# A change to a kernel

A Trainium2 kernel in Tile. Each change is traced through the code before it is run; then its result is given, and at the end why.

## The inputs

From the reference program:

~~~python
D_MODEL = 1024
BATCH = 1
SEQ = 2048
DEPTH = 1
N_MIXERS = 2
N_HEADS = 16
HEAD_DIM = D_MODEL // N_HEADS
KV_LATENT = D_MODEL // 4
IDX_HEADS = 8
IDX_DIM = 64
TOPK_MAX = 256
Q_BLOCK = 128
POOL_WINDOWS = (2, 4, 8, 16)
POOL_GROUPS = len(POOL_WINDOWS)
POOL_GROUP_DIM = D_MODEL // POOL_GROUPS
D_FF = -(-(8 * D_MODEL) // (3 * 256)) * 256
Q_COLS = N_HEADS * HEAD_DIM
QIDX_COLS = IDX_HEADS * IDX_DIM
A_IN_DIM = Q_COLS + KV_LATENT + QIDX_COLS + IDX_DIM + IDX_HEADS
N_A_LAYERS = (DEPTH + N_MIXERS - 1) // N_MIXERS
N_B_LAYERS = DEPTH // N_MIXERS
DEEPNORM_ALPHA = (2 * DEPTH) ** 0.25
DEEPNORM_BETA = (8 * DEPTH) ** -0.25
LN_EPS = 1e-5
RMS_EPS = 1e-6
kernel_name = 'hybrid_dsa_pool_deepnorm'
_drawn_inputs = setup_inputs
def setup_inputs(seed: int = 0) -> dict:
    key = jax.random.key(seed)
    ks = jax.random.split(key, 17)
    nrm = jax.random.normal
    f32 = jnp.float32
    d = D_MODEL
    return {
        'x': nrm(ks[0], (BATCH, SEQ, d), f32),
        'a_w_in': nrm(ks[1], (N_A_LAYERS, d, A_IN_DIM), f32) * d ** -0.5,
        'a_w_uk': nrm(ks[2], (N_A_LAYERS, N_HEADS, KV_LATENT, HEAD_DIM), f32) * KV_LATENT ** -0.5,
        'a_w_uv': nrm(ks[3], (N_A_LAYERS, N_HEADS, KV_LATENT, HEAD_DIM), f32) * KV_LATENT ** -0.5,
        'a_kv_norm_g': 1.0 + 0.02 * nrm(ks[4], (N_A_LAYERS, KV_LATENT), f32),
        'a_w_o': nrm(ks[5], (N_A_LAYERS, Q_COLS, d), f32) * (Q_COLS ** -0.5) * DEEPNORM_BETA,
        'b_w_in': nrm(ks[6], (N_B_LAYERS, d, d), f32) * d ** -0.5,
        'b_w_grp': nrm(ks[7], (N_B_LAYERS, POOL_GROUPS, POOL_GROUP_DIM, POOL_GROUP_DIM), f32) * POOL_GROUP_DIM ** -0.5,
        'b_scale': 1.0 + 0.1 * nrm(ks[8], (N_B_LAYERS, d), f32),
        'b_w_o': nrm(ks[9], (N_B_LAYERS, d, d), f32) * (d ** -0.5) * DEEPNORM_BETA,
        'f_w_gu': nrm(ks[10], (DEPTH, d, 2 * D_FF), f32) * d ** -0.5,
        'f_w_down': nrm(ks[11], (DEPTH, D_FF, d), f32) * (D_FF ** -0.5) * DEEPNORM_BETA,
        'ln_mix_g': 1.0 + 0.02 * nrm(ks[12], (DEPTH, d), f32),
        'ln_mix_b': 0.02 * nrm(ks[13], (DEPTH, d), f32),
        'ln_ffn_g': 1.0 + 0.02 * nrm(ks[14], (DEPTH, d), f32),
        'ln_ffn_b': 0.02 * nrm(ks[15], (DEPTH, d), f32),
    }
def setup_inputs(seed=0):
    import zlib
    import numpy as np
    out = dict(_drawn_inputs(seed))
    spreads = {}
    factors = {'a_kv_norm_g': 8.0,
     'ln_mix_g': 2.771,
     'ln_ffn_g': 8.252,
     'ln_ffn_b': 8.229,
     'ln_mix_b': 6.164}
    for name, (base, spread) in spreads.items():
        noise = np.random.default_rng([zlib.crc32(name.encode()), seed]).standard_normal(out[name].shape)
        drawn = base * np.exp(spread * noise) if base else spread * noise
        out[name] = jnp.asarray(drawn.astype(out[name].dtype))
    for name, factor in factors.items():
        out[name] = (out[name] * factor).astype(out[name].dtype)
    return out
~~~

## The kernel

This version passes the check below. Parts that the changes do not touch are left out, as marked.

~~~python
import math
from contextlib import ExitStack
import numpy as np
import concourse.bass as bass
import concourse.tile as tile
from concourse import mybir
from concourse.masks import make_identity
F32 = mybir.dt.float32
F32R = mybir.dt.float32r
F16 = mybir.dt.float16
BF16 = mybir.dt.bfloat16
I32 = mybir.dt.int32
U16 = mybir.dt.uint16
AF = mybir.ActivationFunctionType
ALU = mybir.AluOpType
AX = mybir.AxisListType
PSUM = bass.MemoryType.PSUM
DRAM = bass.MemoryType.DRAM
P = 128
D = 1024
T = 2048
KT = D // P
H = 16
HD = 64
NPAIR = H // 2
C = 256
IH = 8
TOPK = 256
DFF = 2816
NFF = DFF // P
NB = T // P
QUART = 512
NQUART = T // QUART
BPQ = QUART // P
ALPHA = 2.0 ** 0.25
NEG = -1.0e30
OFF_Q, OFF_C, OFF_QI, OFF_KI, OFF_WI = 0, 1024, 1280, 1792, 1856
WCOLS = 1056
XB = 8
ORDER = [("w", 0), ("i", 0), ("h", 0), ("i", 1), ("i", 2), ("i", 3), ("h", 3), ("h", 2), ("h", 1)]
BITS = {0: [(2, 3)], 1: [(4, 5), (6, 7)], 2: [(8, 9), (10, 11)], 3: [(12, 13), (14, 15)]}
SIGNS = {0: [], 1: [], 2: [], 3: []}
def chunks(n):
    assert n <= 1024 and n != 640
    return [(0, n)] if n <= 512 else [(0, 512), (512, n - 512)]
def wide(n):
    if n == 640:
        c = 384
    elif n <= 1024:
        return [(0, n)]
    else:
        c = {1152: 768, 1280: 768, 1408: 896, 1536: 768, 1664: 768, 1792: 896}.get(n, 1024)
    return [(0, c), (c, n - c)]
def trunk(tc, x, w_in, w_uk, w_uv, kv_g, w_o, w_gu, w_down, lm_g, lm_b, lf_g, lf_b, out, stop=99):
    nc = tc.nc
    store = nc.scalar
    es = ExitStack()
    cst = es.enter_context(tc.tile_pool(name="cst", bufs=1))
    dram = es.enter_context(tc.tile_pool(name="dram", bufs=1, space=DRAM))
    class Banks:
        def __init__(self, name, **tags):
            self.tags = tags
            self.name = name
        def __enter__(self):
            self.cm = tc.tile_pool(name=self.name, bufs=1, space=PSUM, reuse_waits="tile")
            self.pool = self.cm.__enter__()
            return self
        def __exit__(self, *a):
            return self.cm.__exit__(*a)
        def __call__(self, tag):
            n, w = self.tags[tag]
            return self.pool.tile([P, 512 * w], F32, name=tag, tag=tag, bufs=n)
    ident = cst.tile([P, P], F32, name="ident")
    make_identity(nc, ident)
    phalf = cst.tile([P, 1], F32, name="phalf")
    nc.vector.memset(phalf, -0.5)
    one = cst.tile([P, 1], F32, name="one")
    nc.vector.memset(one, 1.0)
    qis = dram.tile([2, IH * HD, T], F32, name="qis")
    qs = dram.tile([NPAIR, 2, P, T], F32, name="qs")
    ks = dram.tile([NPAIR, 2, P, T], F32, name="ks")
    vs = dram.tile([T, D], F32, name="vs")
    os_ = dram.tile([NPAIR, 2, P, T], F32, name="os_")
    hs = dram.tile([T, D], F32, name="hs")
    wkv = dram.tile([4, 2, P, D], F32, name="wkv")
    xs = dram.tile([NQUART, KT, 2, P, QUART], F32, name="xs")
    def f(ap):
        return ap.bitcast(F32)
    def split_lo(lo, src, hi, eng=None):
        (eng or nc.vector).tensor_tensor(out=lo, in0=src, in1=f(hi), op=ALU.subtract)
    def rsqrt_small(pool, var, eps, scale, tag):
        v, y, t, z = (pool.tile([P, 1], F32, name=tag + c, tag=tag + c, bufs=3) for c in "vytz")
        nc.vector.tensor_scalar(out=v, in0=var, scalar1=scale, scalar2=eps, op0=ALU.mult, op1=ALU.add)
        nc.gpsimd.tensor_tensor(out=y, in0=v, in1=phalf, op=ALU.pow)
        nc.vector.tensor_tensor(out=t, in0=y, in1=y, op=ALU.mult)
        nc.vector.tensor_tensor(out=t, in0=t, in1=v, op=ALU.mult)
        nc.vector.tensor_scalar(out=t, in0=t, scalar1=-0.5, scalar2=1.5, op0=ALU.mult, op1=ALU.add)
        nc.vector.tensor_tensor(out=z, in0=t, in1=y, op=ALU.mult)
        return z
    def wview(t, dims):
        n = int(np.prod(dims))
        pat = {2: "p (a b) -> p a b", 3: "p (a b c) -> p a b c"}[len(dims)]
        return t[:, :n].rearrange(pat, **dict(zip("abc", dims)))
    def load_split(pool, tag, dims, loads, nraw=2, nsp=2, cols=WCOLS):
        raw = pool.tile([P, cols], F32, name=tag + "raw", tag=tag + "raw", bufs=nraw)
        hi = pool.tile([P, cols], F32R, name=tag + "hi", tag=tag + "hi", bufs=nsp)
        lo = pool.tile([P, cols], F32R, name=tag + "lo", tag=tag + "lo", bufs=nsp)
        n = int(np.prod(dims))
        for fn, src in loads:
            nc.sync.dma_start(out=fn(wview(raw, dims)), in_=src)
        nc.gpsimd.tensor_scalar(out=hi[:, :n], in0=raw[:, :n], scalar1=1.0, scalar2=1.0, op0=ALU.mult, op1=ALU.mult)
        split_lo(lo[:, :n], raw[:, :n], hi[:, :n], nc.gpsimd)
        return wview(hi, dims), wview(lo, dims)
    def transposed(pool, bk, tag, src, t0, bufs, natbufs=2, spill=None):
        his, los = [], []
        for kt in range(KT):
            xn = pool.tile([P, BPQ, P], F32, name=tag + "n", tag=tag + "n", bufs=natbufs)
            nc.sync.dma_start(out=xn, in_=src[t0:t0 + QUART, kt * P:(kt + 1) * P].rearrange("(a p) c -> p a c", p=P))
            tp = bk("tp")
            for a in range(BPQ):
                nc.tensor.transpose(tp[:, a * P:(a + 1) * P], xn[:, a, :], ident)
            hi = pool.tile([P, QUART], F32R, name=tag + "h", tag=tag + "h", bufs=bufs)
            lo = pool.tile([P, QUART], F32R, name=tag + "l", tag=tag + "l", bufs=bufs)
            nc.scalar.copy(hi, tp)
            split_lo(lo, tp, hi)
            if spill is not None:
                store.dma_start(out=spill[kt, 0], in_=f(hi))
                store.dma_start(out=spill[kt, 1], in_=f(lo))
            his.append(hi)
            los.append(lo)
        return his, los
    def reloaded(pool, tag, src, bufs):
        his, los = [], []
        for kt in range(KT):
            hi = pool.tile([P, QUART], F32R, name=tag + "h", tag=tag + "h", bufs=bufs)
            lo = pool.tile([P, QUART], F32R, name=tag + "l", tag=tag + "l", bufs=bufs)
            nc.sync.dma_start(out=f(hi), in_=src[kt, 0])
            nc.sync.dma_start(out=f(lo), in_=src[kt, 1])
            his.append(hi)
            los.append(lo)
        return his, los
    def mm3(o, terms):
        n = len(terms)
        for i, (lh, ll, rh, rl) in enumerate(terms):
            nc.tensor.matmul(o, lhsT=lh, rhs=rh, start=(i == 0), stop=False)
            nc.tensor.matmul(o, lhsT=lh, rhs=rl, start=False, stop=False)
            nc.tensor.matmul(o, lhsT=ll, rhs=rh, start=False, stop=(i == n - 1))
    w3 = w_in.rearrange("(kt p) c -> p kt c", p=P)
    def kv_weights(pp):
        for i, w in enumerate((w_uk, w_uv)):
            u3 = w.rearrange("h (kt p) d -> p kt h d", p=P)
            for g in range(2):
                wh, wl = load_split(pp, "w", (2, 8, HD), [(lambda v, k=k: v[:, k], u3[:, k, 8 * g:8 * g + 8, :]) for k in range(2)])
                store.dma_start(out=wkv[2 * i + g, 0], in_=f(wh).rearrange("p a b c -> p (a b c)"))
                store.dma_start(out=wkv[2 * i + g, 1], in_=f(wl).rearrange("p a b c -> p (a b c)"))
    def kv_load(pp, i):
        hi = pp.tile([P, WCOLS], F32R, name="whi", tag="whi", bufs=2)
        lo = pp.tile([P, WCOLS], F32R, name="wlo", tag="wlo", bufs=2)
        nc.sync.dma_start(out=f(hi)[:, :D], in_=wkv[i, 0])
        nc.sync.dma_start(out=f(lo)[:, :D], in_=wkv[i, 1])
        return wview(hi, (2, 8, HD)), wview(lo, (2, 8, HD))
    def evac(pp, o, scale, dst, tok):
        hi = pp.tile([P, QUART], F32R, name="evh", tag="evh", bufs=2)
        lo = pp.tile([P, QUART], F32R, name="evl", tag="evl", bufs=2)
        if scale == 1.0:
            nc.scalar.copy(hi, o)
            split_lo(lo, o, hi)
        else:
            nc.scalar.activation(hi, o, AF.Copy, scale=scale)
            nc.vector.scalar_tensor_tensor(lo, o, scale, f(hi), op0=ALU.mult, op1=ALU.subtract)
        store.dma_start(out=dst[0, :, tok], in_=f(hi))
        store.dma_start(out=dst[1, :, tok], in_=f(lo))
    def proj_tile(pp, bk, xx, loads):
        xh, xl = xx
        wh, wl = load_split(pp, "w", (KT, P), loads)
        o = bk("mm")
        mm3(o, [(wh[:, k, :], wl[:, k, :], xh[k], xl[k]) for k in range(KT)])
        return o
    def index_part(pp, bk, st, t):
        t0 = t * QUART
        tok = slice(t0, t0 + QUART)
        xx = transposed(pp, bk, "x", x, t0, XB, spill=xs[t] if t in (1, 2) else None)
        xh, xl = xx
        kst = st["kst"]
        kc = w3[:, :, OFF_KI:OFF_KI + HD]
        o = proj_tile(pp, bk, xx, [(lambda v: v[:, :, 0:HD], kc), (lambda v: v[:, :, HD:P], kc)])
        kh = pp.tile([P, QUART], F32R, name="kh", tag="evh", bufs=2)
        nc.scalar.copy(kh, o)
        nc.vector.tensor_copy(kst[0:HD, tok], f(kh)[0:HD])
        split_lo(kst[HD:P, tok], o[HD:P], kh[HD:P])
        for j in range(IH // 2):
            c0 = OFF_QI + j * P
            o = proj_tile(pp, bk, xx, [(lambda v: v, w3[:, :, c0:c0 + P])])
            evac(pp, o, 0.125, qis[:, j * P:(j + 1) * P], tok)
        halves = [load_split(pp, "w", (4, C + IH), [
            (lambda v: v[:, :, 0:C], w3[:, hf * 4:hf * 4 + 4, OFF_C:OFF_C + C]),
            (lambda v: v[:, :, C:C + IH], w3[:, hf * 4:hf * 4 + 4, OFF_WI:OFF_WI + IH])]) for hf in range(2)]
        cth = pp.tile([P, 2, QUART], F32R, name="cth")
        ctl = pp.tile([P, 2, QUART], F32R, name="ctl")
        st["ct"] = cth, ctl
        for a in range(BPQ):
            sl = slice(a * P, (a + 1) * P)
            cb = bk("mm")
            mm3(cb[:, :C + IH], [(xh[k][:, sl], xl[k][:, sl], halves[k // 4][0][:, k % 4, :], halves[k // 4][1][:, k % 4, :]) for k in range(KT)])
            wi = st["wi"][t * BPQ + a]
            nc.vector.tensor_scalar(out=wi, in0=cb[:, C:C + IH], scalar1=float(np.float32(IH ** -0.5)), scalar2=None, op0=ALU.mult)
            sq = pp.tile([P, C], F32, name="sq", tag="cn", bufs=2)
            ss = pp.tile([P, 1], F32, name="ss", tag="ss", bufs=4)
            nc.scalar.activation(sq, cb[:, :C], AF.Square, accum_out=ss)
            rs = rsqrt_small(pp, ss, 1e-6, 1.0 / C, "rms")
            cn = pp.tile([P, C], F32, name="cn", tag="cn", bufs=2)
            nc.vector.scalar_tensor_tensor(cn, cb[:, :C], rs, st["gb"], op0=ALU.mult, op1=ALU.mult)
            tp = bk("tp")
            for k in range(2):
                nc.tensor.transpose(tp[:, k * P:(k + 1) * P], cn[:, k * P:(k + 1) * P], ident)
            tv = tp[:, :2 * P].rearrange("p (k q) -> p k q", k=2)
            nc.scalar.copy(cth[:, :, sl], tv)
            split_lo(ctl[:, :, sl], tv, cth[:, :, sl])
        return xx
    def scores(pp, bk, st, b):
        q0 = b * P
        wi = st["wi"][b]
        for h in range(IH):
            if h % 4 == 0:
                qd = pp.tile([P, 2, 4, P], F32R, name="qd", tag="qd", bufs=2)
                for e in range(2):
                    for c in range(2):
                        nc.sync.dma_start(out=f(qd)[e * HD:(e + 1) * HD, c],
                                          in_=qis[c, h * HD:(h + 4) * HD, q0:q0 + P].rearrange("(h d) t -> d h t", d=HD))
            for (w0, wn) in wide((b + 1) * P):
                o = bk("sc")
                for (s0, n) in chunks(wn):
                    for c in range(2):
                        nc.tensor.matmul(o[:, s0:s0 + n], lhsT=qd[:, c, h % 4, :], rhs=st["kst"][:, w0 + s0:w0 + s0 + n], start=(c == 0), stop=(c == 1))
                rl = pp.tile([P, 1024], F32, name="rl", tag="rl", bufs=2)
                nc.scalar.activation(rl[:, :wn], o[:, :wn], AF.Relu)
                sv = S[b][:, w0:w0 + wn]
                if h == 0:
                    nc.vector.tensor_scalar(out=sv, in0=rl[:, :wn], scalar1=wi[:, 0:1], scalar2=None, op0=ALU.mult)
                else:
                    nc.vector.scalar_tensor_tensor(sv, rl[:, :wn], wi[:, h:h + 1], sv, op0=ALU.mult, op1=ALU.add)
        dg = S[b][:, q0:q0 + P]
        nc.gpsimd.affine_select(out=dg, in_=dg, pattern=[[-1, P]], compare_op=ALU.is_ge, fill=NEG, base=0, channel_multiplier=1)
    def heads_part(pp, bk, st, t, xx):
        t0 = t * QUART
        tok = slice(t0, t0 + QUART)
        if xx is None:
            xx = reloaded(pp, "x", xs[t], XB)
        for j in range(NPAIR):
            o = proj_tile(pp, bk, xx, [(lambda v: v, w3[:, :, j * P:(j + 1) * P])])
            evac(pp, o, 0.125, qs[j], tok)
    def kv_part(pp, bk, st, t):
        t0 = t * QUART
        tok = slice(t0, t0 + QUART)
        cth, ctl = st["ct"]
        for g in range(2):
            wh, wl = kv_load(pp, g)
            for jj in range(4):
                o = bk("mm")
                w2 = slice(2 * jj, 2 * jj + 2)
                mm3(o, [(wh[:, k, w2, :], wl[:, k, w2, :], cth[:, k, :], ctl[:, k, :]) for k in range(2)])
                evac(pp, o, 1.0, ks[4 * g + jj], tok)
        for g in range(2):
            wh, wl = kv_load(pp, 2 + g)
            for a in range(BPQ):
                sl = slice(a * P, (a + 1) * P)
                o = bk("mm")
                mm3(o, [(cth[:, k, sl], ctl[:, k, sl], wh[:, k, :, :], wl[:, k, :, :]) for k in range(2)])
                ve = pp.tile([P, 512], F32, name="ve", tag="evl", bufs=2)
                nc.scalar.copy(ve, o)
                store.dma_start(out=vs[t0 + a * P:t0 + (a + 1) * P, g * 512:(g + 1) * 512], in_=ve)
    def small(tk, tag, dt=F32, m=1, bufs=2):
        return tk.tile([P, m], dt, name=tag, tag=tag, bufs=bufs)
    def col(t, i):
        return t[:, i:i + 1]
    def topk_bits(tk, grp):
        n = len(grp)
        u = []
        for b in grp:
            L = (b + 1) * P
            v = tk.tile([P, T], BF16, name="v16", tag="v16", bufs=4)
            nc.scalar.copy(v[:, :L], S[b].bitcast(BF16).rearrange("p (l two) -> p l two", two=2)[:, :, 1])
            u.append(v)
        cnt = small(tk, "cnt", m=n)
        ft = tk.tile([P, T], F32, name="ft", tag="ft", bufs=1)
        def count(data, thr):
            for i, b in enumerate(grp):
                L = (b + 1) * P
                nc.vector.tensor_scalar(out=ft.bitcast(data[i].dtype)[:, :L], in0=data[i][:, :L], scalar1=col(thr, i), scalar2=None,
                                        op0=ALU.is_ge, op1=ALU.add, accum_out=col(cnt, i))
        cand, gb_, fc, base, top, ex, scl, inv = (small(tk, k, I32, n) for k in ("cand", "gbit", "fc", "base", "top", "ex", "scl", "inv"))
        zero, exf, cf, gf, thr = (small(tk, k, F32, n) for k in ("zero", "exf", "cf", "gf", "thr"))
        nc.vector.memset(zero, 0.0)
        count(u, zero)
        nc.vector.tensor_scalar(out=gb_, in0=cnt, scalar1=float(TOPK), scalar2=-1.0, op0=ALU.is_lt, op1=ALU.mult)
        nc.vector.tensor_scalar(out=cand, in0=gb_, scalar1=-65536, scalar2=1 << 30, op0=ALU.bitwise_and, op1=ALU.bitwise_xor)
        for bit in range(30, 15, -1):
            count(u, cand.bitcast(F32))
            nc.vector.tensor_scalar(out=gb_, in0=cnt, scalar1=float(TOPK), scalar2=float(1 << bit), op0=ALU.is_lt, op1=ALU.mult)
            nxt = (1 << (bit - 1)) if bit > 16 else 0
            nc.vector.scalar_tensor_tensor(cand, gb_, nxt, cand, op0=ALU.bitwise_xor, op1=ALU.bitwise_xor)
        nc.vector.tensor_scalar(out=fc, in0=cand, scalar1=31, scalar2=65535, op0=ALU.arith_shift_right, op1=ALU.bitwise_and)
        nc.vector.tensor_tensor(out=base, in0=cand, in1=fc, op=ALU.bitwise_or)
        nc.vector.tensor_scalar(out=top, in0=base, scalar1=65535, scalar2=None, op0=ALU.bitwise_xor)
        nc.vector.tensor_scalar(out=ex, in0=cand, scalar1=0x7f800000, scalar2=None, op0=ALU.bitwise_and)
        nc.vector.tensor_scalar(out=exf, in0=ex, scalar1=-1.0, scalar2=float(277 << 23), op0=ALU.mult, op1=ALU.add)
        nc.vector.tensor_scalar(out=scl, in0=exf, scalar1=float(253 << 23), scalar2=None, op0=ALU.min)
        nc.vector.tensor_scalar(out=inv, in0=scl, scalar1=-1.0, scalar2=float(254 << 23), op0=ALU.mult, op1=ALU.add)
        basef, sclf, invf, topf = (t.bitcast(F32) for t in (base, scl, inv, top))
        lo = []
        for i, b in enumerate(grp):
            L = (b + 1) * P
            nc.vector.tensor_scalar(out=ft[:, :L], in0=S[b], scalar1=col(basef, i), scalar2=col(topf, i), op0=ALU.max, op1=ALU.min)
            v = tk.tile([P, T], U16, name="u16", tag="v16", bufs=4)
            nc.vector.tensor_scalar(out=v[:, :L], in0=ft[:, :L], scalar1=col(basef, i), scalar2=col(sclf, i), op0=ALU.subtract, op1=ALU.mult)
            lo.append(v)
        nc.vector.memset(cf, 32768.0)
        for bit in range(15, -1, -1):
            count(lo, cf)
            nc.vector.tensor_scalar(out=gf, in0=cnt, scalar1=float(TOPK), scalar2=-float(1 << bit), op0=ALU.is_lt, op1=ALU.mult)
            nxt = float(1 << (bit - 1)) if bit > 0 else 0.0
            nc.vector.scalar_tensor_tensor(cf, gf, nxt, cf, op0=ALU.add, op1=ALU.add)
        nc.vector.tensor_tensor(out=thr, in0=cf, in1=invf, op=ALU.mult)
        nc.vector.tensor_tensor(out=thr, in0=thr, in1=basef, op=ALU.add)
        for i, b in enumerate(grp):
            select(tk, b, col(thr, i), ft)
    def topk_signs(tk, b):
        L = (b + 1) * P
        ps_ = tk.tile([P, T], BF16, name="sj", tag="v16", bufs=4)
        sm, g = small(tk, "ssum", bufs=4), small(tk, "sg", I32, bufs=4)
        nf = small(tk, "nf", I32, bufs=4)
        def signs(bias):
            nc.scalar.activation(ps_[:, :L], S[b], AF.Sign, bias=bias, accum_out=sm)
        lim = float(2 * TOPK - 1 - L)
        signs(0.0)
        nc.vector.tensor_scalar(out=g, in0=sm, scalar1=lim, scalar2=-1.0, op0=ALU.is_lt, op1=ALU.mult)
        nc.vector.tensor_scalar(out=nf, in0=g, scalar1=-(1 << 30), scalar2=None, op0=ALU.bitwise_xor)
        for bit in range(30, -1, -1):
            signs(nf.bitcast(F32))
            nc.vector.tensor_scalar(out=g, in0=sm, scalar1=lim, scalar2=float(1 << bit), op0=ALU.is_lt, op1=ALU.mult)
            nxt = (1 << (bit - 1)) if bit > 0 else 0
            nc.vector.scalar_tensor_tensor(nf, g, nxt, nf, op0=ALU.bitwise_xor, op1=ALU.bitwise_xor)
        ft = tk.tile([P, T], F32, name="ft", tag="ft", bufs=1)
        fb, sgn, lo, hi, lo2, thr = (small(tk, "t" + k, I32) for k in ("fb", "sgn", "lo", "hi", "lo2", "thr"))
        cnt, dg, lo1, c1, nc_ = (small(tk, "t" + k) for k in ("cnt", "dg", "lo1", "c1", "nc"))
        nc.vector.tensor_scalar(out=fb, in0=nf, scalar1=-(1 << 31), scalar2=None, op0=ALU.bitwise_xor)
        nc.vector.tensor_scalar(out=ft[:, :L], in0=S[b], scalar1=fb.bitcast(F32), scalar2=None, op0=ALU.is_gt, op1=ALU.add, accum_out=cnt)
        nc.vector.tensor_scalar(out=sgn, in0=fb, scalar1=31, scalar2=None, op0=ALU.arith_shift_right)
        nc.vector.tensor_scalar(out=dg, in0=sgn, scalar1=2.0, scalar2=1.0, op0=ALU.mult, op1=ALU.add)
        nc.vector.scalar_tensor_tensor(dg, cnt, float(TOPK), dg, op0=ALU.is_ge, op1=ALU.mult)
        nc.vector.tensor_scalar(out=lo, in0=fb, scalar1=65535, scalar2=None, op0=ALU.bitwise_and)
        nc.vector.tensor_scalar(out=hi, in0=fb, scalar1=-65536, scalar2=None, op0=ALU.bitwise_and)
        nc.vector.tensor_tensor(out=lo1, in0=lo, in1=dg, op=ALU.add)
        nc.vector.tensor_scalar(out=c1, in0=lo1, scalar1=65536.0, scalar2=None, op0=ALU.is_ge)
        nc.vector.scalar_tensor_tensor(nc_, lo1, 0.0, c1, op0=ALU.is_lt, op1=ALU.subtract)
        nc.vector.scalar_tensor_tensor(hi, nc_, -65536.0, hi, op0=ALU.mult, op1=ALU.add)
        nc.vector.tensor_copy(lo2, lo1)
        nc.vector.tensor_scalar(out=lo2, in0=lo2, scalar1=65535, scalar2=None, op0=ALU.bitwise_and)
        nc.vector.tensor_tensor(out=thr, in0=hi, in1=lo2, op=ALU.bitwise_or)
        select(tk, b, thr.bitcast(F32), ft)
    def select(tk, b, thr, ft):
        L = (b + 1) * P
        nthr, sgn, neq, r = (small(tk, "s" + k) for k in ("nthr", "sgn", "neq", "r"))
        nc.vector.tensor_scalar(out=nthr, in0=thr, scalar1=-1.0, scalar2=None, op0=ALU.mult)
        s = tk.tile([P, T], BF16, name="s", tag="v16", bufs=4)
        u = tk.tile([P, T], BF16, name="u", tag="v16", bufs=4)
        nc.scalar.activation(s[:, :L], S[b], AF.Sign, bias=nthr, accum_out=sgn)
        nc.scalar.activation(u[:, :L], s[:, :L], AF.Square, accum_out=neq)
        nc.vector.tensor_tensor(out=r, in0=sgn, in1=neq, op=ALU.add)
        nc.vector.tensor_scalar(out=r, in0=r, scalar1=0.5, scalar2=-float(TOPK), op0=ALU.mult, op1=ALU.add)
        nc.vector.tensor_tensor_scan(ft[:, :L], one.broadcast_to([P, L]), u[:, :L], r, op0=ALU.add, op1=ALU.subtract)
        nc.vector.scalar_tensor_tensor(ft[:, :L], s[:, :L], 4096.0, ft[:, :L], op0=ALU.mult, op1=ALU.subtract)
        o0 = T - P - b * P
        nc.vector.scalar_tensor_tensor(S[b], ft[:, :L], 1.0e30, kd[:, o0:o0 + L], op0=ALU.mult, op1=ALU.min)
    class later:
        def __enter__(self):
            self.p = tc.cur_priority
            tc.cur_priority = self.p + 1000000
        def __exit__(self, *a):
            tc.cur_priority = self.p
    def attention(ap, bk, qlo, nk, nsm):
        part = max(w for b in range(qlo // P, nk // P) for _, w in wide((b + 1) * P))
        for j in range(NPAIR):
            kk = []
            for e in range(2):
                kt_ = ap.tile([P, nk], F32R, name="kk", tag="kk", bufs=4)
                for c in range(2):
                    nc.sync.dma_start(out=f(kt_)[c * HD:(c + 1) * HD], in_=ks[j, c, e * HD:(e + 1) * HD, 0:nk])
                kk.append(kt_)
            vv = ap.tile([P, nk // P, P], F32, name="vv", tag="vv", bufs=2)
            nc.sync.dma_start(out=vv, in_=vs[0:nk, j * P:(j + 1) * P].rearrange("(a p) c -> p a c", p=P))
            for g in range((nk - qlo) // 256):
                q0 = qlo + g * 256
                b0 = q0 // P
                pr = {}
                rsum = [ap.tile([P, 2], F32, name="rsum", tag="rsum", bufs=4) for _ in range(2)]
                for e in range(2):
                    slope = float(np.float32(2.0 ** (-8.0 * (2 * j + e + 1) / H)))
                    qd = ap.tile([P, 2, 256], F32R, name="aqd", tag="aqd", bufs=4)
                    for r in range(2):
                        nc.sync.dma_start(out=f(qd)[r * HD:(r + 1) * HD], in_=qs[j, :, e * HD:(e + 1) * HD, q0:q0 + 256].rearrange("c d t -> d c t"))
                    for i in range(2):
                        b = b0 + i
                        L = (b + 1) * P
                        mx = ap.tile([P, 2], F32, name="mx", tag="mx", bufs=4)
                        su = ap.tile([P, 2], F32, name="su", tag="su", bufs=4)
                        nm = ap.tile([P, 1], F32, name="nm", tag="nm", bufs=4)
                        ws = wide(L)
                        pr[e, i] = []
                        for wi_, (w0, wn) in enumerate(ws):
                            bh = ap.tile([P, part], F32, name="bh", tag="bh", bufs=3)
                            nc.gpsimd.tensor_scalar(out=bh[:, :wn], in0=S[b][:, w0:w0 + wn], scalar1=slope, scalar2=1.0, op0=ALU.mult, op1=ALU.mult)
                            sm = ap.tile([P, part], F32, name="sm", tag="sm", bufs=nsm)
                            pr[e, i].append((w0, wn, sm))
                            o = bk("mm")
                            for (s0, n) in chunks(wn):
                                for c in range(2):
                                    nc.tensor.matmul(o[:, s0:s0 + n], lhsT=qd[:, c, i * P:(i + 1) * P], rhs=kk[e][:, w0 + s0:w0 + s0 + n], start=(c == 0), stop=(c == 1))
                            nc.vector.tensor_tensor_reduce(out=sm[:, :wn], in0=o[:, :wn], in1=bh[:, :wn], scale=1.0, scalar=-3.0e38,
                                                           op0=ALU.add, op1=ALU.max, accum_out=col(mx, wi_))
                        nc.vector.tensor_reduce(out=nm, in_=mx[:, :len(ws)], axis=AX.X, op=ALU.max, negate=True)
                        for wi_, (w0, wn, sm) in enumerate(pr[e, i]):
                            nc.scalar.activation(sm[:, :wn], sm[:, :wn], AF.Exp, bias=nm, accum_out=col(su, wi_))
                        if len(ws) == 2:
                            nc.vector.tensor_tensor(out=col(su, 0), in0=col(su, 0), in1=col(su, 1), op=ALU.add)
                        nc.vector.reciprocal(col(rsum[i], e), col(su, 0))
                def prob(e, i, kb):
                    for (w0, wn, sm) in pr[e, i]:
                        if w0 <= kb * P < w0 + wn:
                            return sm[:, kb * P - w0:(kb + 1) * P - w0]
                ob = bk("oc")
                for kb2 in range(0, b0 + 2, 2):
                    for e in range(2):
                        tp = bk("tp")
                        last = kb2 == b0
                        for k in range(2):
                            for i in range(2):
                                if last and k == 1 and i == 0:
                                    continue
                                at = (k * 2 + i) * P
                                nc.tensor.transpose(tp[:, at:at + P], prob(e, i, kb2 + k), ident)
                        pt = ap.tile([P, 512], F32, name="pt", tag="pt", bufs=6)
                        if last:
                            nc.any.tensor_copy(pt[:, 0:256], tp[:, 0:256])
                            nc.any.tensor_copy(pt[:, 384:512], tp[:, 384:512])
                        else:
                            nc.any.tensor_copy(pt, tp)
                        for k in range(2):
                            kb = kb2 + k
                            lo_ = P if (last and k == 1) else 0
                            nc.tensor.matmul(ob[e * HD:(e + 1) * HD, lo_:256], lhsT=vv[:, kb, e * HD:(e + 1) * HD],
                                             rhs=pt[:, k * 256 + lo_:(k + 1) * 256], start=(kb == 0), stop=(kb == b0 + 1))
                rb = bk("tp")
                for i in range(2):
                    rr = ap.tile([P, 2, HD], F32, name="rr", tag="rr", bufs=2)
                    nc.vector.tensor_copy(rr, rsum[i].rearrange("p (e o) -> p e o", o=1).broadcast_to([P, 2, HD]))
                    nc.tensor.transpose(rb[:, i * P:(i + 1) * P], rr.rearrange("p e d -> p (e d)"), ident)
                rt = ap.tile([P, 256], F32, name="rt", tag="rt", bufs=2)
                nc.scalar.copy(rt, rb[:, :256])
                of = ap.tile([P, 256], F32, name="of", tag="of", bufs=2)
                nc.vector.tensor_tensor(out=of, in0=ob[:, :256], in1=rt, op=ALU.mult)
                oh = ap.tile([P, 256], F32R, name="oh", tag="oh", bufs=2)
                ol = ap.tile([P, 256], F32R, name="ol", tag="ol", bufs=2)
                nc.scalar.copy(oh, of)
                split_lo(ol, of, oh, nc.gpsimd)
                store.dma_start(out=os_[j, 0, :, q0:q0 + 256], in_=f(oh))
                store.dma_start(out=os_[j, 1, :, q0:q0 + 256], in_=f(ol))
    def ln_consts(pool, g, b, tag):
        gt = pool.tile([P, D], F32, name=tag + "g")
        bt = pool.tile([P, D], F32, name=tag + "b")
        nc.sync.dma_start(out=gt, in_=g[0:1, :].broadcast_to([P, D]))
        nc.sync.dma_start(out=bt, in_=b[0:1, :].broadcast_to([P, D]))
        return gt, bt
    def layer_norm(pool, r, gt, bt, tag):
        st = pool.tile([P, 2, 6], F32, name=tag + "st", tag=tag + "st", bufs=2)
        for k in range(2):
            nc.vector.bn_stats(st[:, k, :], r[:, k * 512:(k + 1) * 512])
        mv = pool.tile([P, 2], F32, name=tag + "mv", tag=tag + "mv", bufs=2)
        nc.vector.bn_aggr(mv, st.rearrange("p a b -> p (a b)"))
        rs = rsqrt_small(pool, mv[:, 1:2], 1e-5, 1.0, tag)
        nc.vector.tensor_scalar(out=r, in0=r, scalar1=mv[:, 0:1], scalar2=rs, op0=ALU.subtract, op1=ALU.mult)
        nc.vector.tensor_tensor(out=r, in0=r, in1=gt, op=ALU.mult)
        nc.vector.tensor_tensor(out=r, in0=r, in1=bt, op=ALU.add)
    def out_proj(wp, bk):
# ... lines 485 to 487 left out
        for k in range(KT):
            hi = wp.tile([P, D], F32R, name=f"woh{k}")
            lo = wp.tile([P, D], F32R, name=f"wol{k}")
            raw = wp.tile([P, D], F32, name="woraw", tag="woraw", bufs=2)
# ... lines 492 to 496 left out
        for b in range(NB):
            rows = slice(b * P, (b + 1) * P)
            oh = wp.tile([P, NPAIR, P], F32R, name="oth", tag="oth", bufs=2)
            ol = wp.tile([P, NPAIR, P], F32R, name="otl", tag="otl", bufs=2)
            nc.sync.dma_start(out=f(oh), in_=os_[:, 0, :, rows].rearrange("j p t -> p j t"))
            nc.sync.dma_start(out=f(ol), in_=os_[:, 1, :, rows].rearrange("j p t -> p j t"))
            xr = wp.tile([P, D], F32, name="xr", tag="xr", bufs=2)
            nc.sync.dma_start(out=xr, in_=x[rows, :])
            r = wp.tile([P, D], F32, name="r", tag="r", bufs=2)
# ... lines 506 to 512 left out
    PARTS = [2] * 11
    def ffn(fp, bk):
        gt, bt = ln_consts(fp, lf_g, lf_b, "lf")
        g3 = w_gu.rearrange("(kt p) c -> p kt c", p=P)
        TH = T // 2
        for half in range(2):
# ... lines 519 to 524 left out
            ya = [fp.tile([P, D], F32, name="ya", tag="ya", bufs=8) for _ in range(8)]
            f0 = 0
            for pi, npt in enumerate(PARTS):
                gs, wd = [], []
                for jj in range(npt):
# ... lines 530 to 532 left out
                    raw = fp.tile([P, D], F32, name="wdraw", tag="wdraw", bufs=1)
                    dh = fp.tile([P, D], F32R, name="wdh", tag="wdh", bufs=3)
                    dl = fp.tile([P, D], F32R, name="wdl", tag="wdl", bufs=3)
# ... lines 536 to 539 left out
                    gh = fp.tile([P, TH], F32R, name="gh", tag="gh", bufs=3)
                    gl = fp.tile([P, TH], F32R, name="gl", tag="gl", bufs=3)
                    for q in range(2):
# ... lines 543 to 547 left out
                        sl_ = fp.tile([P, QUART], F32, name="sil", tag="sil", bufs=2)
                        nc.scalar.activation(sl_, og, AF.Silu)
                        nc.vector.tensor_tensor(out=sl_, in0=sl_, in1=ou, op=ALU.mult)
                        nc.scalar.copy(gh[:, qq], sl_)
                        split_lo(gl[:, qq], sl_, gh[:, qq])
                    gs.append((gh, gl))
                for a in range(8):
                    sl = slice(a * P, (a + 1) * P)
                    for n in range(2):
                        cs = slice(n * 512, (n + 1) * 512)
                        o = bk("oc")
                        mm3(o, [(gs[jj][0][:, sl], gs[jj][1][:, sl], wd[jj][0][:, cs], wd[jj][1][:, cs]) for jj in range(npt)])
                        if pi == 0:
                            nc.scalar.copy(ya[a][:, cs], o)
                        else:
                            nc.vector.tensor_tensor(out=ya[a][:, cs], in0=o, in1=ya[a][:, cs], op=ALU.add)
                f0 += npt
            for a in range(8):
                rows = slice(t0 + a * P, t0 + (a + 1) * P)
                hr = fp.tile([P, D], F32, name="hr", tag="hr", bufs=1)
                nc.sync.dma_start(out=hr, in_=hs[rows, :])
                nc.vector.scalar_tensor_tensor(ya[a], hr, ALPHA, ya[a], op0=ALU.mult, op1=ALU.add)
                layer_norm(fp, ya[a], gt, bt, "l2")
                store.dma_start(out=out[rows, :], in_=ya[a])
    with tc.tile_pool(name="sbp", bufs=1, reuse_waits="tile") as sbp:
        kd = sbp.tile([P, T], F16, name="kd")
        S = {b: sbp.tile([P, (b + 1) * P], F32, name=f"S{b}") for b in range(8, NB)}
        with later():
            kdi = S[NB - 1].bitcast(I32)
            nc.gpsimd.iota(kdi, pattern=[[1, T]], base=-(T - P), channel_multiplier=-1)
            nc.vector.tensor_copy(kd, kdi)
        with tc.tile_pool(name="tk", bufs=1, reuse_waits="tile") as tk:
            with tc.tile_pool(name="s0p", bufs=1, reuse_waits="tile") as s0p:
                S.update({b: s0p.tile([P, (b + 1) * P], F32, name=f"S{b}") for b in range(8)})
                with later():
                    for b in range(2):
                        o0 = T - P - b * P
                        L = (b + 1) * P
                        nc.vector.tensor_copy(S[b], kd[:, o0:o0 + L])
                        dg = S[b][:, b * P:L]
                        nc.gpsimd.affine_select(out=dg, in_=dg, pattern=[[-1, P]], compare_op=ALU.is_ge, fill=NEG, base=0, channel_multiplier=1)
                with tc.tile_pool(name="pp", bufs=1, reuse_waits="tile") as pp, Banks("psp", mm=(2, 1), sc=(2, 2), tp=(2, 1)) as bk:
                    st = {"gb": pp.tile([P, C], F32, name="gb"), "kst": pp.tile([P, T], F32R, name="kst"),
                          "wi": [pp.tile([P, IH], F32, name=f"wi{b}") for b in range(NB)]}
                    nc.sync.dma_start(out=st["gb"], in_=kv_g[0:1, :].broadcast_to([P, C]))
                    done = {}
                    for what, t in ORDER:
                        if what == "w":
                            kv_weights(pp)
                        elif what == "i":
                            done[t] = index_part(pp, bk, st, t)
                            for b in range(max(2, t * BPQ), (t + 1) * BPQ):
                                scores(pp, bk, st, b)
                            kv_part(pp, bk, st, t)
                            with later():
                                for grp in BITS[t]:
                                    topk_bits(tk, grp)
                                for b in SIGNS[t]:
                                    topk_signs(tk, b)
                        else:
                            heads_part(pp, bk, st, t, done[t] if t in (0, 3) else None)
                if stop > 1:
                    with tc.tile_pool(name="ap0", bufs=1, reuse_waits="tile") as ap, Banks("psa", mm=(2, 2), tp=(2, 1), oc=(2, 1)) as bk:
                        attention(ap, bk, 0, 1024, 10)
            if stop > 2:
                with tc.tile_pool(name="ap1", bufs=1, reuse_waits="tile") as ap, Banks("psb", mm=(2, 2), tp=(2, 1), oc=(2, 1)) as bk:
                    attention(ap, bk, 1024, 1536, 12)
        if stop > 3:
            with tc.tile_pool(name="ap2", bufs=1, reuse_waits="tile") as ap, Banks("psc", mm=(2, 2), tp=(2, 1), oc=(2, 1)) as bk:
                attention(ap, bk, 1536, 2048, 14)
    if stop > 4:
        with tc.tile_pool(name="wp", bufs=1, reuse_waits="tile") as wp, Banks("psw", mm=(4, 1)) as bk:
            out_proj(wp, bk)
    if stop > 5:
        with tc.tile_pool(name="fp", bufs=1, reuse_waits="tile") as fp, Banks("psf", mm=(4, 1), tp=(2, 1), oc=(2, 1)) as bk:
            ffn(fp, bk)
    es.close()
_INS = ['x', 'a_w_in', 'a_w_uk', 'a_w_uv', 'a_kv_norm_g', 'a_w_o', 'f_w_gu', 'f_w_down', 'ln_mix_g', 'ln_mix_b', 'ln_ffn_g', 'ln_ffn_b']
def program(stop=99):
    import concourse.bacc as bacc
    nc = bacc.Bacc("TRN2", target_bir_lowering=False, num_devices=1)
    shapes = dict(x=(T, D), a_w_in=(D, 1864), a_w_uk=(H, C, HD), a_w_uv=(H, C, HD), a_kv_norm_g=(1, C), a_w_o=(D, D),
                  f_w_gu=(D, 2 * DFF), f_w_down=(DFF, D), ln_mix_g=(1, D), ln_mix_b=(1, D), ln_ffn_g=(1, D), ln_ffn_b=(1, D))
    aps = [nc.dram_tensor("in_" + k, shapes[k], F32, kind="ExternalInput").ap() for k in _INS]
    out = nc.dram_tensor("out_0", (T, D), F32, kind="ExternalOutput").ap()
    with tile.TileContext(nc, schedule_with_timeline_sim=True) as tc:
        trunk(tc, *aps, out, stop=stop)
    return nc, shapes
def kernel(**inputs):
    from concourse.bass_utils import run_bass_kernel_spmd
    nc, shapes = program()
    arrays = {"in_" + k: np.ascontiguousarray(inputs[k]).reshape(shapes[k]) for k in _INS}
    r = run_bass_kernel_spmd(nc, [arrays], core_ids=[0])
    return r.results[0]["out_0"].reshape(1, T, D)
~~~

## The check

Each version is built for the chip and then run in the instruction-level simulator with its race detector on. The run must end, and the outputs must be finite and agree with the reference within bounds. A version can fail by a data race, a semaphore race, a deadlock, NaN or inf, wrong values, a read of memory that it has not written, or a refusal by the build. The simulator fills memory that was never written with NaN and refuses most reads of bytes that still belong to an earlier tile. Tile gives a tile its slot at its first write; tiles of one tag take their slots in the order in which the code first writes them, while other ready work may be reordered; a deadlock over slots is found when the kernel is built. The race detector takes semaphore waits and drains, with what follows from them, as order. Queue order serves between TensorE's matmuls and transposes, except in the row-tile case below; on another engine it does not order a compute instruction's write after an earlier compute instruction's read, whatever the distance. It also counts as data races, when nothing orders them, two engines on one PSUM bank and 32-partition quadrant, reads included; two matmuls from different row tiles of one tiling mode into one bank and quadrant; and two Pool instructions in which different Q7 cores both read or both write the same 16 partitions, the cores being counted from each operand's start partition. A wait on an engine's compute instruction covers its earlier compute instructions. Most reads of SBUF or PSUM bytes last written under another tensor's name are refused, padding included.

## Change 1, to the kernel above

~~~diff
--- before.py
+++ after.py
@@ -37,7 +37,7 @@
 OFF_Q, OFF_C, OFF_QI, OFF_KI, OFF_WI = 0, 1024, 1280, 1792, 1856
 WCOLS = 1056
 XB = 8
-ORDER = [("w", 0), ("i", 0), ("h", 0), ("i", 1), ("i", 2), ("i", 3), ("h", 3), ("h", 2), ("h", 1)]
+ORDER = "i0 w0 k0 h0 i1 k1 i2 k2 i3 k3 h3 h2 h1".split()
 BITS = {0: [(2, 3)], 1: [(4, 5), (6, 7)], 2: [(8, 9), (10, 11)], 3: [(12, 13), (14, 15)]}
 SIGNS = {0: [], 1: [], 2: [], 3: []}
 def chunks(n):
@@ -101,7 +101,7 @@
         n = int(np.prod(dims))
         pat = {2: "p (a b) -> p a b", 3: "p (a b c) -> p a b c"}[len(dims)]
         return t[:, :n].rearrange(pat, **dict(zip("abc", dims)))
-    def load_split(pool, tag, dims, loads, nraw=2, nsp=2, cols=WCOLS):
+    def load_split(pool, tag, dims, loads, nraw=3, nsp=2, cols=WCOLS):
         raw = pool.tile([P, cols], F32, name=tag + "raw", tag=tag + "raw", bufs=nraw)
         hi = pool.tile([P, cols], F32R, name=tag + "hi", tag=tag + "hi", bufs=nsp)
         lo = pool.tile([P, cols], F32R, name=tag + "lo", tag=tag + "lo", bufs=nsp)
@@ -111,14 +111,21 @@
         nc.gpsimd.tensor_scalar(out=hi[:, :n], in0=raw[:, :n], scalar1=1.0, scalar2=1.0, op0=ALU.mult, op1=ALU.mult)
         split_lo(lo[:, :n], raw[:, :n], hi[:, :n], nc.gpsimd)
         return wview(hi, dims), wview(lo, dims)
-    def transposed(pool, bk, tag, src, t0, bufs, natbufs=2, spill=None):
+    def transposed(pool, bk, tag, src, t0, bufs, natbufs=2, nat=None, spill=None):
         his, los = [], []
         for kt in range(KT):
-            xn = pool.tile([P, BPQ, P], F32, name=tag + "n", tag=tag + "n", bufs=natbufs)
-            nc.sync.dma_start(out=xn, in_=src[t0:t0 + QUART, kt * P:(kt + 1) * P].rearrange("(a p) c -> p a c", p=P))
+            if nat is not None:
+                if kt % 4 == 0:
+                    for a in range(BPQ):
+                        nc.sync.dma_start(out=nat[a][:, kt * P:(kt + 4) * P], in_=src[t0 + a * P:t0 + (a + 1) * P, kt * P:(kt + 4) * P])
+                xn = [nat[a][:, kt * P:(kt + 1) * P] for a in range(BPQ)]
+            else:
+                xt = pool.tile([P, BPQ, P], F32, name=tag + "n", tag=tag + "n", bufs=natbufs)
+                nc.sync.dma_start(out=xt, in_=src[t0:t0 + QUART, kt * P:(kt + 1) * P].rearrange("(a p) c -> p a c", p=P))
+                xn = [xt[:, a, :] for a in range(BPQ)]
             tp = bk("tp")
             for a in range(BPQ):
-                nc.tensor.transpose(tp[:, a * P:(a + 1) * P], xn[:, a, :], ident)
+                nc.tensor.transpose(tp[:, a * P:(a + 1) * P], xn[a], ident)
             hi = pool.tile([P, QUART], F32R, name=tag + "h", tag=tag + "h", bufs=bufs)
             lo = pool.tile([P, QUART], F32R, name=tag + "l", tag=tag + "l", bufs=bufs)
             nc.scalar.copy(hi, tp)
@@ -146,13 +153,17 @@
             nc.tensor.matmul(o, lhsT=lh, rhs=rl, start=False, stop=False)
             nc.tensor.matmul(o, lhsT=ll, rhs=rh, start=False, stop=(i == n - 1))
     w3 = w_in.rearrange("(kt p) c -> p kt c", p=P)
-    def kv_weights(pp):
+    def kv_weights():
         for i, w in enumerate((w_uk, w_uv)):
             u3 = w.rearrange("h (kt p) d -> p kt h d", p=P)
             for g in range(2):
-                wh, wl = load_split(pp, "w", (2, 8, HD), [(lambda v, k=k: v[:, k], u3[:, k, 8 * g:8 * g + 8, :]) for k in range(2)])
-                store.dma_start(out=wkv[2 * i + g, 0], in_=f(wh).rearrange("p a b c -> p (a b c)"))
-                store.dma_start(out=wkv[2 * i + g, 1], in_=f(wl).rearrange("p a b c -> p (a b c)"))
+                raw, hi, lo = S[7 + g][:, :D], S[9][:, :D].bitcast(F32R), S[10][:, :D].bitcast(F32R)
+                for k in range(2):
+                    nc.sync.dma_start(out=wview(raw, (2, 8, HD))[:, k], in_=u3[:, k, 8 * g:8 * g + 8, :])
+                nc.scalar.copy(hi, raw)
+                split_lo(lo, raw, hi)
+                store.dma_start(out=wkv[2 * i + g, 0], in_=f(hi))
+                store.dma_start(out=wkv[2 * i + g, 1], in_=f(lo))
     def kv_load(pp, i):
         hi = pp.tile([P, WCOLS], F32R, name="whi", tag="whi", bufs=2)
         lo = pp.tile([P, WCOLS], F32R, name="wlo", tag="wlo", bufs=2)
@@ -160,14 +171,12 @@
         nc.sync.dma_start(out=f(lo)[:, :D], in_=wkv[i, 1])
         return wview(hi, (2, 8, HD)), wview(lo, (2, 8, HD))
     def evac(pp, o, scale, dst, tok):
+        raw = pp.tile([P, QUART], F32, name="evr", tag="evr", bufs=2)
         hi = pp.tile([P, QUART], F32R, name="evh", tag="evh", bufs=2)
         lo = pp.tile([P, QUART], F32R, name="evl", tag="evl", bufs=2)
-        if scale == 1.0:
-            nc.scalar.copy(hi, o)
-            split_lo(lo, o, hi)
-        else:
-            nc.scalar.activation(hi, o, AF.Copy, scale=scale)
-            nc.vector.scalar_tensor_tensor(lo, o, scale, f(hi), op0=ALU.mult, op1=ALU.subtract)
+        nc.scalar.activation(raw, o, AF.Copy, scale=scale)
+        nc.scalar.copy(hi, raw)
+        nc.gpsimd.tensor_tensor(out=lo, in0=raw, in1=f(hi), op=ALU.subtract)
         store.dma_start(out=dst[0, :, tok], in_=f(hi))
         store.dma_start(out=dst[1, :, tok], in_=f(lo))
     def proj_tile(pp, bk, xx, loads):
@@ -179,7 +188,8 @@
     def index_part(pp, bk, st, t):
         t0 = t * QUART
         tok = slice(t0, t0 + QUART)
-        xx = transposed(pp, bk, "x", x, t0, XB, spill=xs[t] if t in (1, 2) else None)
+        n0 = 8 if t == 1 else 12
+        xx = transposed(pp, bk, "x", x, t0, XB, nat=[S[b] for b in range(n0, n0 + 4)], spill=xs[t] if t in (1, 2) else None)
         xh, xl = xx
         kst = st["kst"]
         kc = w3[:, :, OFF_KI:OFF_KI + HD]
@@ -380,6 +390,7 @@
             tc.cur_priority = self.p
     def attention(ap, bk, qlo, nk, nsm):
         part = max(w for b in range(qlo // P, nk // P) for _, w in wide((b + 1) * P))
+        pcopy = nc.scalar.copy if nk < T else nc.any.tensor_copy
         for j in range(NPAIR):
             kk = []
             for e in range(2):
@@ -393,7 +404,8 @@
                 q0 = qlo + g * 256
                 b0 = q0 // P
                 pr = {}
-                rsum = [ap.tile([P, 2], F32, name="rsum", tag="rsum", bufs=4) for _ in range(2)]
+                su = ap.tile([P, 2, 2, 2], F32, name="su", tag="su", bufs=2)
+                rsum = ap.tile([P, 4], F32, name="rsum", tag="rsum", bufs=2)
                 for e in range(2):
                     slope = float(np.float32(2.0 ** (-8.0 * (2 * j + e + 1) / H)))
                     qd = ap.tile([P, 2, 256], F32R, name="aqd", tag="aqd", bufs=4)
@@ -403,7 +415,6 @@
                         b = b0 + i
                         L = (b + 1) * P
                         mx = ap.tile([P, 2], F32, name="mx", tag="mx", bufs=4)
-                        su = ap.tile([P, 2], F32, name="su", tag="su", bufs=4)
                         nm = ap.tile([P, 1], F32, name="nm", tag="nm", bufs=4)
                         ws = wide(L)
                         pr[e, i] = []
@@ -420,10 +431,15 @@
                                                            op0=ALU.add, op1=ALU.max, accum_out=col(mx, wi_))
                         nc.vector.tensor_reduce(out=nm, in_=mx[:, :len(ws)], axis=AX.X, op=ALU.max, negate=True)
                         for wi_, (w0, wn, sm) in enumerate(pr[e, i]):
-                            nc.scalar.activation(sm[:, :wn], sm[:, :wn], AF.Exp, bias=nm, accum_out=col(su, wi_))
-                        if len(ws) == 2:
-                            nc.vector.tensor_tensor(out=col(su, 0), in0=col(su, 0), in1=col(su, 1), op=ALU.add)
-                        nc.vector.reciprocal(col(rsum[i], e), col(su, 0))
+                            nc.scalar.activation(sm[:, :wn], sm[:, :wn], AF.Exp, bias=nm, accum_out=su[:, i, e, wi_:wi_ + 1])
+                one_ = [len(wide((b0 + i + 1) * P)) == 1 for i in range(2)]
+                if all(one_):
+                    nc.vector.reciprocal(rsum.rearrange("p (i e o) -> p i e o", i=2, o=1), su[:, :, :, 0:1])
+                else:
+                    if one_[0]:
+                        nc.vector.memset(su[:, 0, :, 1:2], 0.0)
+                    nc.vector.tensor_reduce(out=rsum, in_=su.rearrange("p i e w -> p (i e) w"), axis=AX.X, op=ALU.add)
+                    nc.vector.reciprocal(rsum, rsum)
                 def prob(e, i, kb):
                     for (w0, wn, sm) in pr[e, i]:
                         if w0 <= kb * P < w0 + wn:
@@ -441,10 +457,10 @@
                                 nc.tensor.transpose(tp[:, at:at + P], prob(e, i, kb2 + k), ident)
                         pt = ap.tile([P, 512], F32, name="pt", tag="pt", bufs=6)
                         if last:
-                            nc.any.tensor_copy(pt[:, 0:256], tp[:, 0:256])
-                            nc.any.tensor_copy(pt[:, 384:512], tp[:, 384:512])
+                            pcopy(pt[:, 0:256], tp[:, 0:256])
+                            pcopy(pt[:, 384:512], tp[:, 384:512])
                         else:
-                            nc.any.tensor_copy(pt, tp)
+                            pcopy(pt, tp)
                         for k in range(2):
                             kb = kb2 + k
                             lo_ = P if (last and k == 1) else 0
@@ -453,7 +469,7 @@
                 rb = bk("tp")
                 for i in range(2):
                     rr = ap.tile([P, 2, HD], F32, name="rr", tag="rr", bufs=2)
-                    nc.vector.tensor_copy(rr, rsum[i].rearrange("p (e o) -> p e o", o=1).broadcast_to([P, 2, HD]))
+                    nc.vector.tensor_copy(rr, rsum[:, 2 * i:2 * i + 2].rearrange("p (e o) -> p e o", o=1).broadcast_to([P, 2, HD]))
                     nc.tensor.transpose(rb[:, i * P:(i + 1) * P], rr.rearrange("p e d -> p (e d)"), ident)
                 rt = ap.tile([P, 256], F32, name="rt", tag="rt", bufs=2)
                 nc.scalar.copy(rt, rb[:, :256])
@@ -573,9 +589,10 @@
         kd = sbp.tile([P, T], F16, name="kd")
         S = {b: sbp.tile([P, (b + 1) * P], F32, name=f"S{b}") for b in range(8, NB)}
         with later():
-            kdi = S[NB - 1].bitcast(I32)
-            nc.gpsimd.iota(kdi, pattern=[[1, T]], base=-(T - P), channel_multiplier=-1)
-            nc.vector.tensor_copy(kd, kdi)
+            kdi = S[NB - 5].bitcast(I32)
+            for k in range(2):
+                nc.gpsimd.iota(kdi[:, :T // 2], pattern=[[1, T // 2]], base=k * T // 2 - (T - P), channel_multiplier=-1)
+                nc.vector.tensor_copy(kd[:, k * T // 2:(k + 1) * T // 2], kdi[:, :T // 2])
         with tc.tile_pool(name="tk", bufs=1, reuse_waits="tile") as tk:
             with tc.tile_pool(name="s0p", bufs=1, reuse_waits="tile") as s0p:
                 S.update({b: s0p.tile([P, (b + 1) * P], F32, name=f"S{b}") for b in range(8)})
@@ -591,29 +608,30 @@
                           "wi": [pp.tile([P, IH], F32, name=f"wi{b}") for b in range(NB)]}
                     nc.sync.dma_start(out=st["gb"], in_=kv_g[0:1, :].broadcast_to([P, C]))
                     done = {}
-                    for what, t in ORDER:
-                        if what == "w":
-                            kv_weights(pp)
-                        elif what == "i":
+                    for what, t in ((o[0], int(o[1])) for o in ORDER):
+                        if what == "i":
                             done[t] = index_part(pp, bk, st, t)
                             for b in range(max(2, t * BPQ), (t + 1) * BPQ):
                                 scores(pp, bk, st, b)
-                            kv_part(pp, bk, st, t)
                             with later():
                                 for grp in BITS[t]:
                                     topk_bits(tk, grp)
                                 for b in SIGNS[t]:
                                     topk_signs(tk, b)
+                        elif what == "w":
+                            kv_weights()
+                        elif what == "k":
+                            kv_part(pp, bk, st, t)
                         else:
                             heads_part(pp, bk, st, t, done[t] if t in (0, 3) else None)
                 if stop > 1:
-                    with tc.tile_pool(name="ap0", bufs=1, reuse_waits="tile") as ap, Banks("psa", mm=(2, 2), tp=(2, 1), oc=(2, 1)) as bk:
+                    with tc.tile_pool(name="ap0", bufs=1, reuse_waits="tile") as ap, Banks("psa", mm=(2, 2), tp=(3, 1), oc=(1, 1)) as bk:
                         attention(ap, bk, 0, 1024, 10)
             if stop > 2:
-                with tc.tile_pool(name="ap1", bufs=1, reuse_waits="tile") as ap, Banks("psb", mm=(2, 2), tp=(2, 1), oc=(2, 1)) as bk:
+                with tc.tile_pool(name="ap1", bufs=1, reuse_waits="tile") as ap, Banks("psb", mm=(2, 2), tp=(3, 1), oc=(1, 1)) as bk:
                     attention(ap, bk, 1024, 1536, 12)
         if stop > 3:
-            with tc.tile_pool(name="ap2", bufs=1, reuse_waits="tile") as ap, Banks("psc", mm=(2, 2), tp=(2, 1), oc=(2, 1)) as bk:
+            with tc.tile_pool(name="ap2", bufs=1, reuse_waits="tile") as ap, Banks("psc", mm=(2, 2), tp=(3, 1), oc=(1, 1)) as bk:
                 attention(ap, bk, 1536, 2048, 14)
     if stop > 4:
         with tc.tile_pool(name="wp", bufs=1, reuse_waits="tile") as wp, Banks("psw", mm=(4, 1)) as bk:
~~~

### Trace

1. The hunks in order.
 - `ORDER` becomes strings: i0, w0, k0, h0, i1, k1 and so on.
 - `load_split` goes to nraw=3, which touches tag `wraw`.
 - `transposed` gains `nat`, loading x into S tiles instead of tag `xn`.
 - `kv_weights` stages in S[7..10].
 - `evac` adds tag `evr` and moves the subtraction to Pool.
 - `index_part` passes S[8..11] for t=1, otherwise S[12..15].
 - `attention`: `pcopy`; `su` becomes one [P,2,2,2] tile; `rsum` becomes one [P,4] tile; the sums and reciprocal are batched.
 - `kdi` moves to S[11] and runs in two halves.
 - The dispatch loop is rewritten. The attention banks become mm 2x2, tp 3, oc 1.

2. Order. Is anything used before it is produced? `kv_part` reads `st["ct"]`, set in `index_part`, and each k follows its own i before the next i. `kv_load` reads `wkv`, written by w0, which precedes k0. h0 follows i0 with no new x tiles between them, and h3 comes before h2 reloads. `xs[1]` and `xs[2]` are spilled in i1 and i2. The order holds.

3. Staging in S. Are the shapes and lifetimes sound?
 - `nat[a][:, kt*P:(kt+4)*P]` covers columns 0..511 at kt=0 and 512..1023 at kt=4. The narrowest tile, S[8], has 1152 columns.
 - In t=0 and t=2, S[12..15] hold x. In t=3 they hold x until the transposes have read it, after which `scores` at h=0 rewrites every column through `wide`.
 - w0 uses S[7] (1024 columns), S[8], S[9] and S[10]. Later x loads or `scores` overwrite them.
 - All of these are one tensor name each, with Tile ordering the writes after the reads. The bitcasts to F32R keep the name.
 - Closed by the per-tile tracking and the full rewrite at h=0.

4. `kdi`. S[11] has 1536 columns and 1024 are used. k=0 gives base -1920 and k=1 gives 1024-1920=-896, which equals the old value at column 1024. The second iota overwrites what the first copy reads, across Pool and DVE, which Tile orders. Values are unchanged.

5. `evac`. Pool reads `raw` and `hi`, both SBUF, so the Trainium skill's PSUM bar on GpSimd is respected. `raw` carries the scale, `hi` is its F32R rounding, and `lo` is the difference. For scale 1.0 this is the old split. Legal.

6. Space in the projection phase, in bytes per partition:
 - cst: 512+32+32 = 576.
 - sbp: 4096 + 100*512 = 55296.
 - s0p: 36*512 = 18432.
 - tk: v16 16384, ft 8192, fourteen small tags 896, four select tags 256, giving 25728.
 - pp: gb 1024, kst 8192, wi 512, wraw 12672, whi and wlo 16896, xh and xl 32768, evr, evh and evl 12288, cth and ctl 8192, cn 2048, ss 128, rms 384, qd 8192, rl 8192, giving 111488.
 - The total is 211520. The Trainium skill puts usable SBUF at about 208 KiB, roughly 212,800, so about 1,300 remain. Tight, but it fits on this sum. The `load_split` lines in `ffn` are left out, so whether nraw=3 reaches them is not judged.

7. PSUM and slots. 4+3+1 = 8 banks. With one `oc`, can a group wait on itself? `ob` is freed by `of`, which needs `rt`, which needs `rb`. `rb` takes its `tp` slot ahead of the next group's transposes, because tags are written in code order. No cycle appears. The last `pt` leaves columns 256..383 unwritten, and the k=1 matmul there reads from 256+128=384, so the gap is not read.

8. The new `su`. Writers: `accum_out=su[:, i, e, wi_:wi_+1]`, for wi_ in range(len(ws)). Column w=1 is thus written only where `wide(L)` has two pieces, or by the memset. Readers: `su[:, :, :, 0:1]` if `all(one_)`, otherwise the whole tile through `su.rearrange("p i e w -> p (i e) w")`. The question is whether every w=1 entry has a writer whenever the whole tile is read.

9. By hand over the groups:
 - First call, g=0: b0=0, L=128 and 256, `one_` = [True, True]. The reciprocal reads w=0 only. Covered.
 - g=1: L=384 and 512, the same.
 - g=2: q0=512, b0=4, so L=640 and 768. `wide(640)` takes `c = 384` and returns [(0,384),(384,256)], two pieces. `wide(768)` returns one. `one_` = [False, True].
 - g=3: b0=6, L=896 and 1024, both one piece.
 - Second call, b0=8: L=1152 and 1280, two pieces each; all later groups likewise.

10. In group g=2, `all(one_)` is False, so the `else` runs. Its guard is `if one_[0]`, which is False, so no memset is issued. Even if it ran, it would clear i=0 rather than i=1. The writes are su[:,0,e,0], su[:,0,e,1] and su[:,1,e,0] for both e. The `tensor_reduce` then reads all eight entries, among them su[:,1,0,1] and su[:,1,1,1], with no writer.

11. Could an earlier group have filled those bytes? `su` has two slots, and g=2 of j=0 is the third tile. Groups 0 and 1 wrote only w=0, and even values left by them would belong to another tile. The bytes lie in space that `ap0` takes over after `pp`, so they either still belong to an earlier tile or were never written. The old code added `col(su, 1)` only `if len(ws) == 2`, per block, so it never made this read.

12. Remainder of that hunk: `rsum[:, 2*i:2*i+2]` matches the layout (i e). The three-way layout of the reciprocal, [P,2,2,1], matches on both sides. `pcopy` on ScalarE may read PSUM.

13. Weighing: steps 2 to 7 close. The read in step 10 happens on every schedule, first at j=0, g=2 of the first attention call. The simulator should refuse it as bytes of an earlier tile. The build space in step 6 is the lesser risk. The forecast is a read of unwritten or foreign memory.

Verdict before the run: it reads memory that it has not written, or goes out of bounds (chance of passing: 3 in 100).

### Result

The version read memory that it had not written, or went out of bounds.

~~~text
RuntimeError: Attempt to read data for sbuf tensor su_7358 (id: 1238) accessed memory that's potentially conflicting with
  - xh_6806 (line 142, 
~~~

## Trying a fix

Step 10 found it: the refused read of `su_7358` is the whole-tile `tensor_reduce` in group g=2, where b0=4 leaves su[:,1,:,1] without a writer. The bytes still belong to `xh_6806`, as step 11 expected. The repair must clear w=1 of each one-piece block i, not only of block 0.

~~~diff
--- before.py
+++ after.py
@@ -437,6 +437,7 @@
                     nc.vector.reciprocal(rsum.rearrange("p (i e o) -> p i e o", i=2, o=1), su[:, :, :, 0:1])
                 else:
-                    if one_[0]:
-                        nc.vector.memset(su[:, 0, :, 1:2], 0.0)
+                    for i in range(2):
+                        if one_[i]:
+                            nc.vector.memset(su[:, i, :, 1:2], 0.0)
                     nc.vector.tensor_reduce(out=rsum, in_=su.rearrange("p i e w -> p (i e) w"), axis=AX.X, op=ALU.add)
                     nc.vector.reciprocal(rsum, rsum)
~~~

With the loop, g=2 clears su[:,1,0,1] and su[:,1,1,1], so all eight entries have a writer before the reduce; zeros leave the sums unchanged. Groups from b0=8 on have two pieces per block and need none. No tile grows, so the space total stays. The build already got past allocation. What remains is a second fault hidden behind this one, in the later attention calls or in `ffn`, which seems unlikely. Chance of passing: 88 in 100.

The patched version passed the check.

The run confirms that the patch cures the fault; the patched version was not run on a chip. Each entry that the reduce reads now has a writer. The batched sums stay, and nothing of the change is given up. By the code, summing for each block only the columns that its pieces wrote would also mend it (not run). One correction: "as step 11 expected" is wrong, since step 11 left open "or were never written"; step 13 expected the refusal. No run tested the other hunks alone.

## Why change 1 failed

The rule that decides the case is that most reads of bytes which still belong to an earlier tile are refused, this `tensor_reduce` among them. It comes from the check; the missing writer comes from the code. Before the change, `if len(ws) == 2` guarded the read of `col(su, 1)` block by block.

By the code a chip would add leftover bytes to block 5's sums and scale its outputs wrongly (not run).

The trace in hindsight. Steps 9, 10 and 11 decided it, and they hold. Step 11 left open whether the bytes belonged to an earlier tile or had never been written; the message settles it as the former.

The space sum of step 6, recounted, is again 211520 bytes, and since the patched version was built and passed, that doubt closes for this build. The left-out `ffn` lines, noted in step 6, carried no weight in the verdict before the run.

To carry over. When per-block partial sums are merged into one tile and reduced whole, list for each group which entries the loops write. Include splits that are not monotone in length, such as `wide(640)` against `wide(768)`, and check the fill guard for every block index.
